# Moving the first eight gate-phase weight sums and the T4 token difference from the Vector engine to GpSimd

A Trainium2 kernel in raw Bass, reviewed for correctness before it was run.

## The reference

~~~python
import jax, jax.numpy as jnp
from jax import lax
import numpy as np
D_MODEL = 1024
BATCH = 1
SEQ = 2048
DEPTH = 1
ATTN_HEADS = 8
ATTN_KV_HEADS = 2
ATTN_HEAD_DIM = 64
ATTN_GROUP = ATTN_HEADS // ATTN_KV_HEADS
WINDOW = 128
ATTN_BLOCK = 128
ROT_DIM = ATTN_HEAD_DIM // 4
ROPE_THETA = 500000.0
ATTN_Q_WIDTH = ATTN_HEADS * ATTN_HEAD_DIM
ATTN_KV_WIDTH = ATTN_KV_HEADS * ATTN_HEAD_DIM
DN_HEADS = 4
DN_KEY_DIM = 128
DN_VAL_DIM = 128
DN_CONV = 4
DN_CHUNK = 64
DN_K_WIDTH = DN_HEADS * DN_KEY_DIM
DN_V_WIDTH = DN_HEADS * DN_VAL_DIM
DN_CONV_DIM = 2 * DN_K_WIDTH + DN_V_WIDTH
MIX_WIDTH = ATTN_Q_WIDTH + DN_V_WIDTH
FFN_HIDDEN = ((-(-8 * D_MODEL // 3) + 255) // 256) * 256
NORM_EPS = 1e-6
IN_SPLIT_SIZES = (ATTN_Q_WIDTH, ATTN_KV_WIDTH, ATTN_KV_WIDTH, DN_CONV_DIM,
                  DN_HEADS, DN_HEADS, DN_V_WIDTH, D_MODEL, D_MODEL)
IN_WIDTH = sum(IN_SPLIT_SIZES)
kernel_name = "hybrid_swa_sink_gdn_swiglu_adaln"
F32 = jnp.float32
def rms_norm(x, gain):
    xf = x.astype(F32)
    y = xf * lax.rsqrt(jnp.mean(xf * xf, axis=-1, keepdims=True) + NORM_EPS)
    return (y * gain.astype(F32)).astype(x.dtype)
def l2_norm(x):
    return x * lax.rsqrt(jnp.sum(x * x, axis=-1, keepdims=True) + NORM_EPS)
def modulate(h, shift, scale):
    return h * (1 + scale[:, None, :]) + shift[:, None, :]
def partial_rope(x, cos, sin):
    half = ROT_DIM // 2
    x1 = x[..., :half].astype(F32)
    x2 = x[..., half:ROT_DIM].astype(F32)
    rot = jnp.concatenate([x1 * cos - x2 * sin, x2 * cos + x1 * sin], axis=-1)
    return jnp.concatenate([rot.astype(x.dtype), x[..., ROT_DIM:]], axis=-1)
def sliding_window_attention(q, k, v, sinks):
    B, S = q.shape[0], q.shape[1]
    nb = S // ATTN_BLOCK
    qb = q.astype(F32).reshape(B, nb, ATTN_BLOCK, ATTN_KV_HEADS, ATTN_GROUP, ATTN_HEAD_DIM)
    def with_prev(t):
        tb = t.astype(F32).reshape(B, nb, ATTN_BLOCK, ATTN_KV_HEADS, ATTN_HEAD_DIM)
        prev = jnp.pad(tb, ((0, 0), (1, 0), (0, 0), (0, 0), (0, 0)))[:, :-1]
        return jnp.concatenate([prev, tb], axis=2)
    kb = with_prev(k)
    vb = with_prev(v)
    s = jnp.einsum('bnqhgd,bnkhd->bnhgqk', qb, kb) * (ATTN_HEAD_DIM ** -0.5)
    qi = jnp.arange(ATTN_BLOCK)[:, None] + ATTN_BLOCK
    kj = jnp.arange(2 * ATTN_BLOCK)[None, :]
    dist = qi - kj
    band = (dist >= 0) & (dist < WINDOW)
    key_pos = jnp.arange(nb)[:, None] * ATTN_BLOCK + kj - ATTN_BLOCK
    valid = band[None] & (key_pos >= 0)[:, None, :]
    s = jnp.where(valid[None, :, None, None], s, -jnp.inf)
    sink = sinks.astype(F32).reshape(ATTN_KV_HEADS, ATTN_GROUP)[None, None, :, :, None, None]
    m = jnp.maximum(jnp.max(s, axis=-1, keepdims=True), sink)
    p = jnp.exp(s - m)
    probs = p / (jnp.sum(p, axis=-1, keepdims=True) + jnp.exp(sink - m))
    o = jnp.einsum('bnhgqk,bnkhd->bnqhgd', probs, vb)
    return o.reshape(B, S, ATTN_Q_WIDTH)
def causal_short_conv(x, w):
    y = lax.conv_general_dilated(x, w, window_strides=(1,), padding=[(DN_CONV - 1, 0)],
                                 dimension_numbers=('NWC', 'WIO', 'NWC'),
                                 feature_group_count=x.shape[-1])
    return jax.nn.silu(y)
def gated_delta_rule(q, k, v, g, beta):
    B, S, H, dk = q.shape
    dv = v.shape[-1]
    n = S // DN_CHUNK
    C = DN_CHUNK
    def chunk(t):
        return t.reshape(B, n, C, H, -1).transpose(0, 1, 3, 2, 4)
    q = chunk(q) * (dk ** -0.5)
    k = chunk(k)
    v = chunk(v)
    g = g.reshape(B, n, C, H).transpose(0, 1, 3, 2)
    beta = beta.reshape(B, n, C, H).transpose(0, 1, 3, 2)
    gc = jnp.cumsum(g, axis=-1)
    incl = jnp.tril(jnp.ones((C, C), dtype=bool))
    strict = jnp.tril(jnp.ones((C, C), dtype=bool), -1)
    decay = jnp.exp(jnp.where(incl, gc[..., :, None] - gc[..., None, :], -jnp.inf))
    kb = k * beta[..., None]
    L = jnp.where(strict, jnp.einsum('bnhid,bnhjd->bnhij', kb, k) * decay, 0.0)
    eye = jnp.eye(C, dtype=F32)
    T = lax.linalg.triangular_solve(L + eye, jnp.broadcast_to(eye, L.shape), left_side=True,
                                    lower=True, unit_diagonal=True)
    u = jnp.einsum('bnhij,bnhjd->bnhid', T, v * beta[..., None])
    w = jnp.einsum('bnhij,bnhjd->bnhid', T, kb * jnp.exp(gc)[..., None])
    a_intra = jnp.einsum('bnhid,bnhjd->bnhij', q, k) * decay
    q_dec = q * jnp.exp(gc)[..., None]
    g_last = gc[..., -1:]
    k_dec = k * jnp.exp(g_last - gc)[..., None]
    chunk_decay = jnp.exp(g_last[..., 0])
    def step(state, xs):
        u_c, w_c, q_c, k_c, a_c, d_c = xs
        v_new = u_c - jnp.einsum('bhcd,bhde->bhce', w_c, state)
        o_c = (jnp.einsum('bhcd,bhde->bhce', q_c, state)
               + jnp.einsum('bhij,bhje->bhie', a_c, v_new))
        state = state * d_c[..., None, None] + jnp.einsum('bhcd,bhce->bhde', k_c, v_new)
        return state, o_c
    xs = (jnp.moveaxis(u, 1, 0), jnp.moveaxis(w, 1, 0), jnp.moveaxis(q_dec, 1, 0),
          jnp.moveaxis(k_dec, 1, 0), jnp.moveaxis(a_intra, 1, 0), jnp.moveaxis(chunk_decay, 1, 0))
    state0 = jnp.zeros((B, H, dk, dv), dtype=F32)
    _, o = lax.scan(step, state0, xs)
    return o.transpose(1, 0, 3, 2, 4).reshape(B, S, H, dv)
def token_mixers(h, positions, w_in, conv_w, q_norm_g, k_norm_g, sinks, a_log, dt_bias,
                 dn_norm_g, w_branch, w_out):
    B, S, _ = h.shape
    split_idx = np.cumsum(IN_SPLIT_SIZES)[:-1].tolist()
    proj = h @ w_in
    aq, ak, av, dn_qkv, dn_b, dn_a, dn_z, gate_a, gate_d = jnp.split(proj, split_idx, axis=-1)
    aq = rms_norm(aq.reshape(B, S, ATTN_HEADS, ATTN_HEAD_DIM), q_norm_g)
    ak = rms_norm(ak.reshape(B, S, ATTN_KV_HEADS, ATTN_HEAD_DIM), k_norm_g)
    av = av.reshape(B, S, ATTN_KV_HEADS, ATTN_HEAD_DIM)
    inv_freq = ROPE_THETA ** (-jnp.arange(0, ROT_DIM, 2, dtype=F32) / ROT_DIM)
    ang = positions.astype(F32)[..., None] * inv_freq
    cos = jnp.cos(ang)[:, :, None, :]
    sin = jnp.sin(ang)[:, :, None, :]
    aq = partial_rope(aq, cos, sin)
    ak = partial_rope(ak, cos, sin)
    o_attn = sliding_window_attention(aq, ak, av, sinks)
    qkv = causal_short_conv(dn_qkv, conv_w)
    dq, dk_, dv_ = jnp.split(qkv, [DN_K_WIDTH, 2 * DN_K_WIDTH], axis=-1)
    dq = l2_norm(dq.reshape(B, S, DN_HEADS, DN_KEY_DIM).astype(F32))
    dk_ = l2_norm(dk_.reshape(B, S, DN_HEADS, DN_KEY_DIM).astype(F32))
    dv_ = dv_.reshape(B, S, DN_HEADS, DN_VAL_DIM).astype(F32)
    beta = jax.nn.sigmoid(dn_b.astype(F32))
    g = -jnp.exp(a_log.astype(F32)) * jax.nn.softplus(dn_a.astype(F32) + dt_bias.astype(F32))
    o_dn = gated_delta_rule(dq, dk_, dv_, g, beta)
    o_dn = rms_norm(o_dn, dn_norm_g) * jax.nn.silu(
        dn_z.astype(F32).reshape(B, S, DN_HEADS, DN_VAL_DIM))
    o_dn = o_dn.reshape(B, S, DN_V_WIDTH)
    y_attn = o_attn.astype(h.dtype) @ w_branch[:ATTN_Q_WIDTH]
    y_dn = o_dn.astype(h.dtype) @ w_branch[ATTN_Q_WIDTH:]
    merged = jax.nn.sigmoid(gate_a) * y_attn + jax.nn.sigmoid(gate_d) * y_dn
    return merged @ w_out
def swiglu(h, w_gate_up, w_down):
    gate, up = jnp.split(h @ w_gate_up, 2, axis=-1)
    return (jax.nn.silu(gate) * up) @ w_down
def setup_inputs(seed: int = 0) -> dict:
    key = jax.random.key(seed)
    ks = jax.random.split(key, 24)
    D = D_MODEL
    def nrm(k, shape, fan_in):
        return jax.random.normal(k, shape, F32) * (fan_in ** -0.5)
    def gain(k, shape):
        return 1.0 + 0.02 * jax.random.normal(k, shape, F32)
    x = jax.random.normal(ks[0], (BATCH, SEQ, D), F32)
    c = jax.random.normal(ks[1], (BATCH, D), F32)
    offset = jax.random.randint(ks[2], (BATCH, 1), 0, 4096, dtype=jnp.int32)
    positions = offset + jnp.arange(SEQ, dtype=jnp.int32)[None, :]
    dt = jnp.exp(jax.random.uniform(ks[13], (DEPTH, DN_HEADS), F32,
                                    jnp.log(0.001), jnp.log(0.1)))
    return {
        "x": x,
        "c": c,
        "positions": positions,
        "ada_w": nrm(ks[3], (DEPTH, D, 6 * D), D),
        "ada_b": 0.01 * jax.random.normal(ks[4], (DEPTH, 6 * D), F32),
        "norm1_g": gain(ks[5], (DEPTH, D)),
        "w_in": nrm(ks[6], (DEPTH, D, IN_WIDTH), D),
        "conv_w": nrm(ks[7], (DEPTH, DN_CONV, 1, DN_CONV_DIM), DN_CONV),
        "q_norm_g": gain(ks[8], (DEPTH, ATTN_HEAD_DIM)),
        "k_norm_g": gain(ks[9], (DEPTH, ATTN_HEAD_DIM)),
        "sinks": 0.5 * jax.random.normal(ks[10], (DEPTH, ATTN_HEADS), F32),
        "a_log": jnp.log(jax.random.uniform(ks[11], (DEPTH, DN_HEADS), F32, 1.0, 16.0)),
        "dt_bias": dt + jnp.log(-jnp.expm1(-dt)),
        "dn_norm_g": gain(ks[12], (DEPTH, DN_VAL_DIM)),
        "w_branch": nrm(ks[14], (DEPTH, MIX_WIDTH, D), ATTN_Q_WIDTH),
        "w_out": nrm(ks[15], (DEPTH, D, D), D),
        "norm2_g": gain(ks[16], (DEPTH, D)),
        "w_gate_up": nrm(ks[17], (DEPTH, D, 2 * FFN_HIDDEN), D),
        "w_down": nrm(ks[18], (DEPTH, FFN_HIDDEN, D), FFN_HIDDEN),
    }
def reference(x, c, positions, ada_w, ada_b, norm1_g, w_in, conv_w, q_norm_g, k_norm_g,
              sinks, a_log, dt_bias, dn_norm_g, w_branch, w_out, norm2_g, w_gate_up, w_down):
    cond = jax.nn.silu(c)
    for l in range(DEPTH):
        mod = cond @ ada_w[l] + ada_b[l]
        shift1, scale1, gate1, shift2, scale2, gate2 = jnp.split(mod, 6, axis=-1)
        h = modulate(rms_norm(x, norm1_g[l]), shift1, scale1)
        x = x + gate1[:, None, :] * token_mixers(
            h, positions, w_in[l], conv_w[l], q_norm_g[l], k_norm_g[l], sinks[l], a_log[l],
            dt_bias[l], dn_norm_g[l], w_branch[l], w_out[l])
        h = modulate(rms_norm(x, norm2_g[l]), shift2, scale2)
        x = x + gate2[:, None, :] * swiglu(h, w_gate_up[l], w_down[l])
    return x
_drawn_inputs = setup_inputs
def setup_inputs(seed=0):
    import zlib
    import numpy as np
    out = dict(_drawn_inputs(seed))
    spreads = {}
    factors = {'ada_b': 3.852,
     'norm1_g': 6.297,
     'q_norm_g': 36.043,
     'k_norm_g': 33.046,
     'sinks': 200.0,
     'dn_norm_g': 22.564,
     'norm2_g': 15.323}
    for name, (base, spread) in spreads.items():
        noise = np.random.default_rng([zlib.crc32(name.encode()), seed]).standard_normal(out[name].shape)
        drawn = base * np.exp(spread * noise) if base else spread * noise
        out[name] = __import__('jax').numpy.asarray(drawn.astype(out[name].dtype))
    for name, factor in factors.items():
        out[name] = (out[name] * factor).astype(out[name].dtype)
    return out
~~~

## The kernel before

This version passed the check below.

Parts that the change does not touch are left out, as marked.

~~~python
import concourse.bass as bass
from concourse import mybir
import numpy as np
P = 128
D = 1024
SEQ = 2048
HEADS, KV_HEADS, HEAD_DIM = 8, 2, 64
GROUP = HEADS // KV_HEADS
ROT = HEAD_DIM // 4
THETA = 500000.0
DN_HEADS, DN_DIM, TAPS = 4, 128, 4
FFN = 2816
EPS = 1e-6
KD = D // P
BLK = 512
NB = SEQ // BLK
NT = BLK // P
QKW = (HEADS + KV_HEADS) * HEAD_DIM
ATW = QKW + KV_HEADS * HEAD_DIM
DNT = 3 * DN_HEADS
NFT = FFN // P
NPAIR = NFT // 2
HALO = TAPS - 1
PAIRS = tuple(i + GROUP * a for i in range(GROUP) for a in range(KV_HEADS))
BASE = 32
NBASE = P // BASE
NC = NT * DN_HEADS
GROUPS = P // 32
GCK = 32 + NC
C_DN = ATW
C_BA = C_DN + DNT * P
C_Z = C_BA + 2 * DN_HEADS
C_GA = C_Z + DN_HEADS * DN_DIM
C_GD = C_GA + D
U_DN = 0
U_AT = U_DN + DNT
U_Z = U_AT + 2 * (ATW // 256)
U_GATE = U_Z + 4
U_BRANCH = U_GATE + 2 * KD
U_OUT = U_BRANCH + KD
U_PER = U_OUT + 8
RING = 3
assert U_PER % RING == 0
UW = 1024
J_BA = 0
J_DN = J_BA + 2
J_AT = J_DN + DNT
J_Z = J_AT + 2 * 3
J_GATE = J_Z + 4
J_BRANCH = J_GATE + 2 * KD
J_OUT = J_BRANCH + 2 * KD
J_PER = J_OUT + 8
assert J_PER % 4 == 0
LAST = NB - 1
N_OPEN, N_DOWN = 0, 4
N_NEXT = (1, 2, 5, 6)
N_OUT = {1: 3, 3: 7}
NORMS = 8
# ... lines 59 to 64 left out
SQUARE_AT = {2: (0,), 3: (1,), 4: (2,), 5: (3,), 6: (4, 5), 7: (6, 7)}
SCALE_AT = {2: (0,), 3: (1, 2), 4: (3, 4), 5: (5, 6), 6: (7,)}
def j_dn(c):
    return J_DN + c if c >= 2 else c
J_BOTH = J_BA + 2
# ... lines 70 to 81 left out
UNITS, BANKS = sequence()
# ... lines 83 to 94 left out
LAST_USE, HALVES = last_uses()
ADA_FIRST, ADA_TURNS = 4, 12
ADA_PIECE = (2, 0, 3, 1) + tuple(range(4, 12))
ADA_ROWS = (0, 1, 2, 3)
ADA_SUMS = (4, 5, 6, 7, 8, 9, 10, 11)
ADA_BUFFER = (0, 1, 2, 3, 0, 1, 0, 1, 0, 1, 0, 1)
ADA_LANDED = (16, 16, 16, 16, 48, 48, 80, 80, 112, 112, 144, 144)
ADA_BANK = (2, 3, 2, 3, 2, 2, 2, 2, 2, 2, 2, 2)
ADA_ISSUE = {4: (0,), 6: (1,), 18: (2,), 20: (3,)}
# ... lines 104 to 111 left out
GATE_ORDER = gate_order()
GATE_AT = {step: n for n, step in enumerate(GATE_ORDER)}
N_GATE = len(GATE_ORDER)
DOWN_PRODUCTS = (1, 2, 6, 5, 7, 3, 4)
DOWN_ORDER = [(p, kk) for p in DOWN_PRODUCTS for kk in range(NPAIR)]
N_DOWN_STEPS = len(DOWN_ORDER)
N_STEPS = N_GATE + N_DOWN_STEPS
assert N_GATE == 7 * NFT and N_STEPS == 231
SUMMED = [p in (3, 5, 6, 7) for _, p in GATE_ORDER] + [p in (3, 6, 7) for p, _ in DOWN_ORDER]
N_SUMS = sum(SUMMED)
PARTS, W_AHEAD, T_RING = 6, 3, 5
HIDDEN_AT = {1: 0, 2: 1, 3: 2, 5: 3, 6: 4, 7: 5, 4: 6}
FW = 512
# ... lines 125 to 139 left out
ACT_TASKS, SUM_TASKS = act_tasks(), sum_tasks()
# ... lines 141 to 145 left out
def layer_program(nc, x, cond, pos, ada_w, ada_bc, g1, g2, qkg, sinks, a_log, dt_bias, conv_w,
                  dn_g, w_ba_cols, wstream, wgate, wdown, out):
    fp32, fp32r, i8, i32 = mybir.dt.float32, mybir.dt.float32r, mybir.dt.int8, mybir.dt.int32
    ALU, ACT, AX = mybir.AluOpType, mybir.ActivationFunctionType, mybir.AxisListType
# ... lines 150 to 206 left out
    HW = [P, DN_HEADS, P]
# ... lines 208 to 249 left out
    WQ = NPAIR * FW * 4
# ... lines 251 to 272 left out
    fw_hi = [at(f"fw_hi{k}", [P, FW], fp32r, place_hi + 2048 * k)[0] for k in range(PARTS)]
    fw_lo = [at(f"fw_lo{k}", [P, FW], fp32r, place_lo + 2048 * k)[0] for k in range(PARTS)]
    ident = sb("ident", [P, P])
    tri = sb("tri", [P, P])
# ... lines 277 to 311 left out
    TH = [P, NT, DN_HEADS]
# ... lines 313 to 322 left out
    d_bias = sb("d_bias", [P, 4])
    w_sa1 = sb("w_sa1", [P, FW])
    w_sa = (w_sa0, w_sa1)
    NPOS = SEQ // P
    pos_i, o = at("pos_i", [P, NPOS], i32, place_pos)
# ... lines 328 to 331 left out
    park_nt, park_at, park_kd, park_vr, image_t, image_u = [
        nc.dram_tensor(f"scratch_{n}", (P, NC, P), fp32, kind="Internal").ap()
        for n in ("nt", "at", "kd", "vr", "t", "u")]
    park_x = [nc.dram_tensor(f"scratch_x{b}", (P, KD, BLK), fp32, kind="Internal").ap() for b in range(NB)]
    park_t = [nc.dram_tensor(f"scratch_hid{k}", (NPAIR, P, 7, BLK), fp32, kind="Internal").ap() for k in range(NB // 2)]
    gb = nc.alloc_psum_tensor("gb", [P, 4 * 512], fp32)
    mb = nc.alloc_psum_tensor("mb", [P, 4 * 512], fp32)
# ... lines 339 to 366 left out
    def sig(name, per, before=0):
        return Signal(nc.alloc_semaphore(name), per, before)
    w_loaded = [nc.alloc_semaphore(f"w_loaded{s}") for s in range(RING)]
# ... lines 370 to 375 left out
    def root_of(which):
        return mb[:, 0:512] if which in N_OUT.values() else mb[:, 512:1024]
    def gate_raw(b, v):
        return raw_last if v % 4 == 3 else w_raw[(U_PER * (b + 1) + v % 4) % RING]
    def part_slot(b, n):
        r = n + W_AHEAD
        return 2 * ((U_PER * (b + 1) + r // 2 - 1) % RING) + r % 2
    def raw_slot(m):
        return (m + 1) % 6
    def weight_part(b, n):
        if n < N_GATE:
            i, p = GATE_ORDER[n]
            if p in (1, 2):
                return gate_raw(b, 2 * i)[:, (p - 1) * FW:p * FW]
            if p == 4:
                return gate_raw(b, 2 * i + 1)[:, FW:2 * FW]
            return (w_sa if p in (5, 3) else w_sb)[i % 2][:, :]
        p, kk = DOWN_ORDER[n - N_GATE]
        if p in (1, 2, 4):
# ... lines 395 to 404 left out
    a_evac, v_evac = nc.alloc_semaphore("a_evac"), nc.alloc_semaphore("v_evac")
# ... lines 406 to 408 left out
    n_added, n_stat, n_ms, n_pow, n_spread = [
        nc.alloc_semaphore(f"n_{s}") for s in ("added", "stat", "ms", "pow", "spread")]
    x_loaded = nc.alloc_semaphore("x_loaded")
# ... lines 412 to 425 left out
        sig(s, NT) for s in ("tok_turned", "d_sq", "d_ssq", "d_root", "vr_ready", "kd_ready", "masked", "gram", "decays",
                             "f_ready", "q_decayed")]
    parked = [sig(f"parked{k}", 128) for k in range(2)]
    gathered, imaged_t, imaged_u, first_t, first_u = [
        sig(s, 16 * NBASE) for s in ("gathered", "imaged_t", "imaged_u", "first_t", "first_u")]
    begun, inverted, transposed = sig("begun", 1), sig("inverted", 1), sig("transposed", 1)
    summed = sig("summed", 2 * NT)
    tri_loaded = [sig(f"tri_loaded{k}", 96) for k in range(2)]
    vr_loaded, ak_loaded = sig("vr_loaded", 64), sig("ak_loaded", 128)
    x_prod, x_ready, y_prod, t_merged, ks_prod, r_ready, x2_prod, x2_ready, up_prod, u_merged = [
        sig(s, NT) for s in ("x_prod", "x_ready", "y_prod", "t_merged", "ks_prod", "r_ready", "x2_prod", "x2_ready",
                             "up_prod", "u_merged")]
    z_prod, v_ready, kv_prod, s_ready = (sig("z_prod", NT), sig("v_ready", NT), sig("kv_prod", NT), sig("s_ready", NT, 1))
    o_sq, o_ssq, o_rstd, o_ready, o_turned, dn_saved = [
        sig(s, NT) for s in ("o_sq", "o_ssq", "o_rstd", "o_ready", "o_turned", "dn_saved")]
    oT_high, oT_ready = sig("oT_high", 2), sig("oT_ready", 2)
    gate_open, mg_full, mg_high, mg_ready = [sig(s, KD) for s in ("gate_open", "mg_full", "mg_high", "mg_ready")]
    p_sum, p_high, p_ready, p_used = (sig("p_sum", N_SUMS), sig("p_high", N_STEPS), sig("p_ready", N_STEPS),
                                      sig("p_used", N_STEPS))
    gate_acts, gate_sums = sig("gate_acts", len(ACT_TASKS)), sig("gate_sums", len(SUM_TASKS))
    spill_ready = sig("spill_ready", NPAIR)
    tk_raw, tk_high, tk_ready = sig("tk_raw", 12), sig("tk_high", 20), sig("tk_ready", 20)
    raw_in = [nc.alloc_semaphore(f"raw_in{k}") for k in range(6)]
    slots = [sum(raw_slot(step) == k for step in range(N_DOWN_STEPS)) for k in range(6)]
    gate_loads = [16 * (2 * NFT // 4) if k < 4 else 0 for k in range(6)]
    f_loaded = [Signal(raw_in[k], gate_loads[k] + 16 * slots[k]) for k in range(4)]
    t_loaded = [Signal(raw_in[k], gate_loads[k] + 16 * slots[k], gate_loads[k]) for k in range(6)]
    t_high, t_ready = sig("t_high", N_DOWN_STEPS), sig("t_ready", N_DOWN_STEPS)
    d_evac, d_last = sig("d_evac", 28), sig("d_last", 3)
    consts_in, cond_in, pool_set, pos_in, picks_set, picks_summed, w_ba_in = [
        nc.alloc_semaphore(s) for s in ("consts_in", "cond_in", "pool_set", "pos_in", "picks_set", "picks_summed", "w_ba_in")]
    ada_in = [nc.alloc_semaphore(f"ada_in{k}") for k in range(4)]
    c_silu, ada_rows, ada_kept, ada_done, ada_prod, ada_read, ang_done, sin_done, nea_exp = [
        nc.alloc_semaphore(s) for s in ("c_silu", "ada_rows", "ada_kept", "ada_done", "ada_prod", "ada_read", "ang_done",
                                        "sin_done", "nea_exp")]
    zeroed = nc.alloc_semaphore("zeroed")
    ada_half = [nc.alloc_semaphore(f"ada_half{k}") for k in range(4)]
    x_half = nc.alloc_semaphore("x_half")
    alone = nc.alloc_semaphore("alone")
    N_CONSTS, N_COND = 6, 4
    wq_first = [Signal(ada_half[k], 16, 16) for k in range(3)]
    wq_in = {1: Signal(ada_half[3], 48, 16), 2: Signal(x_half, 48, 16), 3: Signal(pos_in, 48, 16)}
    xd_in = [Signal(ada_in[k], 16, (144, 144, 16, 16)[k]) for k in range(4)]
# ... lines 469 to 476 left out
    with nc.Block() as block:
        @block.sync
        def _(sp):
# ... lines 480 to 494 left out
            load_piece(0)
            sp.dma_start(xs[:, first_half, :], x_t[0, :, first_half, :]).then_inc(x_half, 16)
            sp.dma_start(xs[:, last_half, :], x_t[0, :, last_half, :]).then_inc(x_loaded, 16)
            load_piece(1)
            load_unit_at_once(0)
# ... lines 500 to 508 left out
            def load_later(turn):
                former = [t for t in range(turn) if ADA_BUFFER[t] == ADA_BUFFER[turn]]
                if former and former[-1] in ADA_ROWS:
                    sp.wait_ge(ada_rows, ADA_ROWS.index(former[-1]) + 1)
                elif former:
                    sp.wait_ge(ada_done, ADA_SUMS.index(former[-1]) + 1)
                if turn in (8, 9):
# ... lines 516 to 566 left out
            for b in range(NB):
                for u in range(U_PER):
# ... lines 569 to 599 left out
                    if u in (U_BRANCH + 3, U_BRANCH + 4):
# ... lines 601 to 605 left out
                        for k in (0, 2):
                            part = slice(4 * (u - U_BRANCH - 3) + k, 4 * (u - U_BRANCH - 3) + k + 2)
                            sp.dma_start(xs[:, part, :], source[:, part, :]).then_inc(x_loaded, 16)
                    if b == 0 and u == U_DN + 9:
                        clear_images()
# ... lines 611 to 617 left out
                def load_raw(v):
                    sp.dma_start(gate_raw(b, v)[:, :], wgate[v]).then_inc(f_loaded[v % 4].sem, 16)
                for i in range(NFT):
                    for v in (2 * i, 2 * i + 1):
                        if v < 3:
                            sp.wait_ge(w_ready.sem, w_ready.at(b, U_OUT + 6 + v))
                        elif v == 3:
                            sp.wait_ge(dn_saved.sem, dn_saved.at(b, NT))
                        else:
                            sp.wait_ge(p_ready.sem, p_ready.at(be, GATE_AT[i - 2, 4 if v % 2 else 7] + 1))
                        load_raw(v)
                    if i % 2 and i >= 3:
# ... lines 630 to 641 left out
                def load_residual(k):
                    side, first = ((0, 0), (1, 0), (1, 4), (0, 4))[k]
                    part = slice(first, first + 4)
                    sp.dma_start(xd[:, side, part, :], park_x[b - 1 + side][:, part, :]).then_inc(xd_in[k].sem, 16)
                sp.wait_ge(p_used.sem, p_used.at(be, GATE_AT[NFT - 1, 1] + 1))
                load_down(0, 0)
                sp.wait_ge(p_ready.sem, p_ready.at(be, GATE_AT[NFT - 2, 4] + 1))
                for step in range(N_DOWN_STEPS):
                    if step == 0:
                        sp.wait_ge(spilled.sem, spilled.at(be, 16 * (NPAIR - 1)))
                    if step == 2:
                        sp.wait_ge(p_used.sem, p_used.at(be, GATE_AT[NFT - 1, 2] + 1))
                        load_down(0, 1)
                    if step == 3:
                        sp.wait_ge(p_ready.sem, p_ready.at(be, N_GATE))
                    if step == NPAIR - 1:
                        sp.wait_ge(spilled.sem, spilled.at(be, 16 * NPAIR))
# ... lines 659 to 675 left out
                    if step == 61 and b < LAST:
                        sp.wait_ge(p_ready.sem, p_ready.at(be, N_GATE + 55))
                        for k in (0, 2, 4, 6):
                            sp.dma_start(xs_d[:, k:k + 2, :], x_t[b + 1, :, k:k + 2, :]).then_inc(x_loaded, 16)
# ... lines 680 to 683 left out
        def _(pool):
            pool.memset(tri[:, :], 1.0)
            pool.memset(gtm[:, :], 1.0)
            pool.memset(ones[:, :], 1.0)
            pool.memset(ident[:, :], 1.0)
            pool.memset(minus_half[:, :], -0.5)
            pool.memset(plus_half[:, :], 0.5)
            pool.memset(minus_one[:, :], -1.0)
            pool.memset(of_32[:, :], 1.0 / 32)
            pool.memset(neg_first[:, :], -1e30)
            pool.memset(m_prev[:, :], 1)
            pool.memset(halo[:, :, :], 0.0)
            pool.memset(state[:, :, :], 0.0)
            pool.memset(v_prev[:, :], 0.0)
            pool.memset(kT[1][:, :], 0.0)
            pool.drain()
            def keep(ap, pattern, base, mult, op=ALU.is_ge):
                pool.affine_select(out=ap, in_=ap, compare_op=op, fill=0.0, base=base, pattern=pattern,
                                   channel_multiplier=mult)
            keep(ident[:, :], [[-1, P]], 0, 1, ALU.is_equal)
            keep(tri[:, :], [[1, P]], 0, -1)
            keep(gtm[:, :], [[-1, P]], -1, 1)
            keep(m_prev[:, :], [[1, P]], -1, -1)
            pool.drain().then_inc(pool_set, 1)
            def power(dst, src, width, ready, value, done):
                pool.wait_ge(ready.sem, value)
                pool.tensor_tensor(dst, src, minus_half[:, 0:width], ALU.pow).then_inc(done.sem, 1)
            def norm_power(which):
                pool.wait_ge(n_ms, which + 1)
                pool.tensor_tensor(n_rs[:, :], n_ss[:, :], minus_half[:, 0:NT], ALU.pow).then_inc(n_pow, 1)
            norm_power(N_OPEN)
            for b in range(NB):
                def key_root(t):
                    pool.wait_ge(d_ssq.sem, d_ssq.at(b, t + 1))
                    pool.tensor_tensor(d_rt[:, :], d_ss[:, 4:8], plus_half[:, :], ALU.pow).then_inc(d_root.sem, 1)
                def attention_power(t):
                    power(a_rs[:, :], a_ss[:, :], HEADS + KV_HEADS, at_ssq, at_ssq.at(b, t + 1), at_rstd)
                for t in range(NT):
                    key_root(t)
                def invert_sum(t, g):
                    a_sum = a_sm[:, 4 * g:4 * g + 4]
                    pool.wait_ge(exped.sem, exped.at(b, 2 * t + g + 1))
                    pool.tensor_tensor(a_sum, a_sum, minus_one[:, :], ALU.pow).then_inc(summed.sem, 1)
                def out_power(c):
                    power(o_rs[:, :], o_ss[:, :], DN_HEADS, o_ssq, o_ssq.at(b, c + 1), o_rstd)
                attention_power(0)
                for t in range(NT):
                    invert_sum(t, 0)
                    invert_sum(t, 1)
                    if t < 2:
                        attention_power(t + 1)
                    if t == 1:
                        attention_power(3)
                    if t >= 2:
                        out_power(t - 2)
                for c in (2, 3):
                    out_power(c)
                norm_power(N_NEXT[b])
                if b % 2:
                    norm_power(N_OUT[b])
                if b == 1:
                    norm_power(N_DOWN)
        @block.scalar
        def _(act):
            act.wait_ge(cond_in, 16 * N_COND)
            act.activation(cs[:, :], cs[:, :], ACT.Silu).then_inc(c_silu, 1)
            def unit_used(b, u):
                g = b * U_PER + u
                if g >= 0:
                    which, n = LAST_USE[g]
                    signal = full if which == "full" else half_done
                    act.wait_ge(signal.sem, signal.at(0, n))
            def split(b, u):
                s = slot(b, u)
                if b * U_PER + u >= NB * U_PER:
                    return
                act.wait_ge(w_loaded[s], 16 * ((b * U_PER + u) // RING + 1))
                unit_used(b, u - RING)
                if b == 2 and u < RING:
                    act.wait_ge(p_used.sem, p_used.at(0, (229, 231, 227)[u]))
                act.activation(w_hi[s][:, :], w_raw[s][:, :], ACT.Copy).then_inc(w_high.sem, 1)
            def norm_squares(which, k, x_tile):
# ... lines 766 to 772 left out
            def norm_high(which, k):
                mod, source = (1, xs[:, k, :]) if which in (2, 6) else (0, nf[:, k % 2, :])
                act.wait_ge(n_scaled.sem, n_scaled.at(which, k + 1))
                act.activation(h_hi[:, k, :], source, ACT.Identity, bias=mod_b[:, mod, k:k + 1]).then_inc(n_high.sem, 1)
# ... lines 777 to 780 left out
            def high(b, n):
# ... lines 782 to 786 left out
                if n < N_GATE:
                    i, p = GATE_ORDER[n]
                    if p in (1, 4):
                        v = 2 * i + (p == 4)
                        act.wait_ge(f_loaded[v % 4].sem, f_loaded[v % 4].at(be, 16 * (v // 4 + 1)))
                else:
                    p, kk = DOWN_ORDER[n - N_GATE]
                    if p == 1:
                        if kk in (0, 2, 6):
                            act.wait_ge(wq_first[(0, 2, 6).index(kk)].sem, wq_first[(0, 2, 6).index(kk)].at(be, 16))
                    elif kk == 0 and p in (2, 4):
                        act.wait_ge(wq_in[1 if p == 2 else 3].sem, wq_in[1 if p == 2 else 3].at(be, 48))
                if SUMMED[n]:
                    act.wait_ge(p_sum.sem, p_sum.at(be, sums_upto(n)))
                act.activation(fw_hi[part_slot(b, n)][:, :], weight_part(b, n), ACT.Copy).then_inc(p_high.sem, 1)
            def token_high(b, step):
                be, k = b // 2, raw_slot(step)
                act.wait_ge(t_loaded[k].sem, t_loaded[k].at(be, 16 * (step // 6 + 1)))
                if step < T_RING:
                    act.wait_ge(p_used.sem, p_used.at(be, GATE_AT[NFT - 1, 6 if step < 2 else 3] + 1))
                else:
                    act.wait_ge(p_used.sem, p_used.at(be, N_GATE + step - T_RING + 1))
                act.activation(td_hi[step % T_RING][:, :], td_raw[k][:, :], ACT.Copy).then_inc(t_high.sem, 1)
            def keep_product(be, i, p):
                k, kept, taken = {1: (0, "snap1", "c11"), 5: (1, "snap5", "c22"), 6: (2, "snap2", "c12")}[p]
                act.wait_ge(p_used.sem, p_used.at(be, GATE_AT[i, p] + 1))
                if i >= 2:
                    act.wait_ge(gate_sums.sem, gate_sums.at(be, SUM_TASKS[i - 2, taken]))
                act.activation(snap[k][i % 2][:, :], bank_of(i, p), ACT.Copy).then_inc(gate_acts.sem, 1)
            def open_gate(be, i, side):
                act.wait_ge(gate_sums.sem, gate_sums.at(be, SUM_TASKS[i, ("c11", "c12")[side]]))
                act.activation(c_sum[side][i % 2][:, :], c_sum[side][i % 2][:, :], ACT.Silu).then_inc(gate_acts.sem, 1)
            def after_step(b, n):
                i, p = GATE_ORDER[n]
                if p in (1, 5, 6):
                    keep_product(b // 2, i, p)
                if p == 6:
                    open_gate(b // 2, i, 0)
                if p == 7:
                    open_gate(b // 2, i, 1)
            def tile_high(be, which, k):
                raw = {5: k + 1, 6: 5 + k, 2: 8, 3: 8, 4: 9 + k}[which]
                act.wait_ge(tk_raw.sem, tk_raw.at(be, raw))
                if which in (2, 6, 3):
                    hi, source = {2: (b22_hi, x1[:, 4 + k, :]), 6: (t2_hi, xs[:, k, :]), 3: (t3_hi, x1[:, k, :])}[which]
                    bias = d_bias[:, k:k + 1] if which == 3 else mod_b[:, 1, 4 + k:5 + k]
                    act.activation(hi[:, k, :], source, ACT.Identity, bias=bias).then_inc(tk_high.sem, 1)
                else:
                    hi, source = {5: (t1_hi, t_tmp[k % 2][:, :]), 4: (t4_hi, xs[:, 4 + k, :])}[which]
                    act.activation(hi[:, k, :], source, ACT.Copy).then_inc(tk_high.sem, 1)
            def store_quarter(b, k):
                be = b // 2
                side, first, done = ((0, 0, 8), (1, 0, 24), (1, 4, 20), (0, 4, 28))[k]
                for c in range(2):
                    part = slice(first + 2 * c, first + 2 * c + 2)
                    act.wait_ge(d_evac.sem, d_evac.at(be, done - 2 + 2 * c))
                    act.dma_start(out_t[b - 1 + side, :, part, :], xd[:, side, part, :]).then_inc(out_stored[k].sem, 16)
            act.wait_ge(pool_set, 1)
            act.activation(ident_r[:, :], ident[:, :], ACT.Copy)
            act.activation(above[:, :], gtm[:, :], ACT.Copy, scale=-1e30)
            act.wait_ge(picks_summed, 1)
            act.activation(rows_of[:, :, :], of_tile[0:GCK, 0, :].unsqueeze(2).to_broadcast([GCK, NT, P]), ACT.Copy
                           ).then_inc(picks_set, 1)
            def keep_rows(turn):
                act.wait_ge(ada_rows, ADA_ROWS.index(turn) + 1)
# ... lines 852 to 856 left out
            for k in range(KD):
                if k == 4:
                    act.wait_ge(x_loaded, 16)
                norm_squares(N_OPEN, k, xs[:, k, :])
            act.wait_ge(ang_done, 2)
            act.activation(sinb[:, :, :], ang_r[:, :, :], ACT.Sin).then_inc(sin_done, 1)
# ... lines 863 to 1180 left out
        def _(dve):
            TWO_PI = 2 * np.pi
            T1, T2 = 6.25, 17.0 / 512.0
            T3 = TWO_PI - T1 - T2
            HALF = ROT // 2
            freq = (np.float32(THETA) ** (-np.arange(0, ROT, 2, dtype=np.float32) / np.float32(ROT))).astype(np.float32)
            MAGIC = float(1.5 * 2 ** 23)
# ... lines 1188 to 1232 left out
            def norm_low(which, k):
                mod, source = (1, xs[:, k, :]) if which in (2, 6) else (0, nf[:, k % 2, :])
                dve.wait_ge(n_high.sem, n_high.at(rank_of(which), k + 1))
                dve.scalar_tensor_tensor(h_lo[:, k, :], source, mod_b[:, mod, k:k + 1], h_hi[:, k, :].bitcast(fp32),
                                         ALU.add, ALU.subtract).then_inc(n_ready.sem, 1)
            dve.wait_ge(pool_set, 1)
            dve.memset(g_wide[:, :], 0.0)
# ... lines 1240 to 1309 left out
            def low(b, n):
                be, k = b // 2, part_slot(b, n)
                dve.wait_ge(p_high.sem, p_high.at(be, n + 1))
                dve.tensor_tensor(fw_lo[k][:, :], weight_part(b, n), fw_hi[k][:, :].bitcast(fp32), ALU.subtract
                                  ).then_inc(p_ready.sem, 1)
            def weight_sum(b, n):
                be = b // 2
                if not SUMMED[n]:
# ... lines 1318 to 1320 left out
                if n < N_GATE:
                    i, p = GATE_ORDER[n]
                    gate, up = gate_raw(b, 2 * i), gate_raw(b, 2 * i + 1)
                    if p == 5:
                        v = 2 * i + 1
                        dve.wait_ge(f_loaded[v % 4].sem, f_loaded[v % 4].at(be, 16 * (v // 4 + 1)))
                        last = dve.tensor_tensor(out, up[:, 0:FW], up[:, FW:], ALU.add)
                    elif p == 6:
# ... lines 1329 to 1333 left out
                else:
# ... lines 1335 to 1346 left out
                    else:
                        dve.tensor_tensor(out, a12, a11, ALU.add)
                        dve.drain()
                        last = dve.tensor_tensor(out, out, sd[:, kk, :], ALU.subtract)
                last.then_inc(p_sum.sem, 1)
            def token_low(b, step):
                dve.wait_ge(t_high.sem, t_high.at(b // 2, step + 1))
                k = step % T_RING
                dve.tensor_tensor(td_lo[k][:, :], td_raw[raw_slot(step)][:, :], td_hi[k][:, :].bitcast(fp32), ALU.subtract
                                  ).then_inc(t_ready.sem, 1)
            def tile_low(be, which, k):
                place = (5, 6, 2, 3, 4).index(which)
                dve.wait_ge(tk_high.sem, tk_high.at(be, 4 * place + k + 1))
                if which in (2, 6, 3):
                    lo, hi, source = {2: (b22_lo, b22_hi, x1[:, 4 + k, :]), 6: (t2_lo, t2_hi, xs[:, k, :]),
# ... lines 1362 to 1365 left out
                else:
                    lo, hi, source = {5: (t1_lo, t1_hi, t_tmp[k % 2][:, :]), 4: (t4_lo, t4_hi, xs[:, 4 + k, :])}[which]
                    last = dve.tensor_tensor(lo[:, k, :], source, hi[:, k, :].bitcast(fp32), ALU.subtract)
                last.then_inc(tk_ready.sem, 1)
            def hidden_sums(be, q):
                b11, b21, b22, t1, t2, t3, t4, b12 = [spill[:, k, :] for k in range(8)]
# ... lines 1372 to 1376 left out
                dve.drain()
                dve.tensor_tensor(t4, b21, t2, ALU.subtract).then_inc(spill_ready.sem, 1)
            def add_down(be, p):
                first = 4 * DOWN_PRODUCTS.index(p)
# ... lines 1381 to 1421 left out
            NH = HEADS + KV_HEADS
# ... lines 1423 to 1453 left out
            for b in range(NB):
# ... lines 1455 to 1487 left out
                def gates_4():
                    dve.wait_ge(g_cp.sem, g_cp.at(b, 1))
                    dve.tensor_scalar(g_ngc[:, :, :], gcs[:, 0], -1.0, None, ALU.mult)
                    dve.tensor_tensor(g_r[:, :, :], gcs[:, 1], gcs[:, 0], ALU.subtract).then_inc(g_diff.sem, 1)
                    dve.wait_ge(gc_rows.sem, gc_rows.at(b, 1))
                    dve.tensor_tensor(gc_full[:, :, :], m(2)[0:GCK, 0:1, :].to_broadcast([GCK, DN_HEADS, P]),
# ... lines 1494 to 1722 left out
                dve.wait_ge(oT_high.sem, oT_high.at(b, 1))
                dve.tensor_tensor(oA_lo[:, :, :], oT[:, 0:4, :], oA_hi[:, :, :].bitcast(fp32), ALU.subtract
                                  ).then_inc(oT_ready.sem, 1)
                split_gate(14)
# ... lines 1727 to 1733 left out
                dve.wait_ge(oT_high.sem, oT_high.at(b, 2))
                dve.tensor_tensor(oD_lo[:, :, :], oT[:, 4:8, :], oD_hi[:, :, :].bitcast(fp32), ALU.subtract
                                  ).then_inc(oT_ready.sem, 1)
                for i in range(KD + 1):
# ... lines 1738 to 1747 left out
                    if i:
                        dve.wait_ge(mg_high.sem, mg_high.at(b, i))
                        dve.tensor_tensor(mg_lo[:, i - 1, :], br_m[(i - 1) % 2][:, :], mg_hi[:, i - 1, :].bitcast(fp32),
                                          ALU.subtract).then_inc(mg_ready.sem, 1)
                    for k in SQUARE_AT.get(i - 1, ()):
                        if k:
# ... lines 1754 to 1763 left out
                for i in range(KD):
# ... lines 1765 to 1767 left out
                    if i < KD - 1:
                        while waiting:
                            norm_low(N_NEXT[b], waiting.pop(0))
                        for k in SCALE_AT.get(i, ()):
                            norm_scale(N_NEXT[b], k, xs[:, k, :])
                            waiting.append(k)
                    if b % 2 and i > 1:
                        norm_add(N_OUT[b], i - 1)
                    if i < 5 or (b % 2 == 0 and i < 7):
                        split(b, U_OUT + i + 3)
                    elif b % 2 and i == 5:
                        low(b, 0)
                    elif b % 2 and i == 6:
                        low(b, 1)
                        low(b, 2)
                while waiting:
                    norm_low(N_NEXT[b], waiting.pop(0))
                if b % 2 == 0:
                    continue
                be, which = b // 2, N_OUT[b]
                if b == 1:
                    dve.tensor_tensor(d_bias[:, :], mod_b[:, 1, 4:8], mod_b[:, 1, 0:4], ALU.subtract)
                low(b, 3)
                norm_mean(which)
                weight_sum(b, 4)
                weight_sum(b, 5)
                low(b, 4)
                low(b, 5)
                dve.wait_ge(stored.sem, stored.at(b + 1, 0))
                for k in range(5):
                    if k < 4:
                        norm_scale(which, k, x1[:, k, :])
                        dve.drain()
                        dve.tensor_tensor(t_tmp[k % 2][:, :], x1[:, k, :], xs[:, k, :], ALU.subtract).then_inc(tk_raw.sem, 1)
                    if k:
                        tile_low(be, 5, k - 1)
                weight_sum(b, 6)
                weight_sum(b, 7)
                low(b, 6)
                low(b, 7)
                for k in range(5):
                    if k < 4:
                        norm_scale(which, 4 + k, x1[:, 4 + k, :])
                        dve.drain()
                        dve.tensor_tensor(x1[:, k, :], x1[:, 4 + k, :], x1[:, k, :], ALU.subtract)
                        dve.drain()
                        dve.tensor_tensor(xs[:, k, :], x1[:, k, :], xs[:, k, :], ALU.add).then_inc(tk_raw.sem, 1)
                    if k:
                        tile_low(be, 6, k - 1)
                weight_sum(b, 8)
                weight_sum(b, 9)
                low(b, 8)
                low(b, 9)
                for k in range(4):
                    tile_low(be, 2, k)
                weight_sum(b, 10)
                weight_sum(b, 11)
                low(b, 10)
                low(b, 11)
                for k in range(4):
                    tile_low(be, 3, k)
                low(b, 12)
                low(b, 13)
                for k in range(5):
                    if k < 4:
                        dve.tensor_tensor(xs[:, 4 + k, :], xs[:, 4 + k, :], xs[:, k, :], ALU.subtract).then_inc(tk_raw.sem, 1)
                    if k:
                        tile_low(be, 4, k - 1)
                for n in (2, 3, 8, 9, 10, 11):
                    after_step(b, n)
                weight_sum(b, 15)
                seen = 12
                for n in range(14, N_STEPS):
                    for k in range(seen, n - (PARTS if n < N_GATE else T_RING) + 1):
                        after_step(b, k)
                        seen = k + 1
                    step = n - N_GATE
                    if b < LAST and step == 72:
                        norm_mean(N_DOWN)
                    low(b, n)
                    if step >= 0:
                        token_low(b, step)
                    if n + 2 < N_STEPS:
                        weight_sum(b, n + 2)
                    if b < LAST and 60 < step < 60 + KD:
                        norm_add(N_DOWN, step - 60)
                    if b < LAST and step >= 74:
                        for k in ((0, 1), (2, 3), tuple(range(4, KD + 1)))[step - 74]:
                            if k < KD:
# ... lines 1857 to 1866 left out
        def _(pe):
# ... lines 1868 to 1929 left out
            def free_bank(b, j):
                g = b * J_PER + j - 4
                if b == 2 and j < 4:
                    pe.wait_ge(d_evac.sem, d_evac.at(0, 25 + j))
                elif g >= 0:
                    pe.wait_ge(a_evac if BANKS[g] == "A" else v_evac, emptied(0, g + 1, BANKS[g]))
            def by_feature(b, u, j, hi, lo, kk=range(KD), first=0, count=None):
# ... lines 1937 to 1982 left out
            def gate_bank_free(b, i, p):
                be = b // 2
                if p == 1 and i < 2:
                    pe.wait_ge(s_ready.sem, s_ready.at(b, NT))
                    pe.wait_ge(dn_saved.sem, dn_saved.at(b, NT))
                elif p in (1, 2, 5) and i >= 2:
                    pe.wait_ge(gate_sums.sem, gate_sums.at(be, SUM_TASKS[i - 2, {1: "hid", 2: "c11", 5: "c12"}[p]]))
                elif p in (2, 5):
                    pe.wait_ge(v_evac, emptied(b, J_OUT + (5 if p == 2 else 7) + i, "V"))
                elif p in (6, 3, 7):
                    pe.wait_ge(gate_acts.sem, gate_acts.at(be, ACT_TASKS[i, {6: "snap1", 3: "snap5", 7: "snap2"}[p]]))
                else:
                    pe.wait_ge(gate_sums.sem, gate_sums.at(be, SUM_TASKS[i, "c22"]))
            def gate_product(b, n, k):
                i, p = GATE_ORDER[n]
                if k == 0:
                    pe.wait_ge(p_ready.sem, p_ready.at(b // 2, n + 1))
                    gate_bank_free(b, i, p)
                hi, lo, first = {1: (h_hi, h_lo, 0), 2: (h_hi, h_lo, 4), 3: (b22_hi, b22_lo, 0), 4: (t4_hi, t4_lo, 0),
# ... lines 2002 to 2012 left out
            for b in range(NB):
# ... lines 2014 to 2328 left out
                for place in range(5):
                    for k in range(4):
                        pe.wait_ge(tk_ready.sem, tk_ready.at(be, 4 * place + k + 1))
                        gate_product(b, 4 + 2 * place, k)
                        gate_product(b, 5 + 2 * place, k)
                for n in range(14, N_GATE):
                    if n == N_GATE - 1:
                        pe.wait_ge(p_ready.sem, p_ready.at(be, N_GATE + 1))
                        pe.wait_ge(t_ready.sem, t_ready.at(be, 1))
                        pe.wait_ge(gate_sums.sem, gate_sums.at(be, SUM_TASKS[NFT - 1, "c12"]))
# ... lines 2339 to 2342 left out
                for n in range(N_GATE, N_STEPS):
                    step = n - N_GATE
                    p, kk = DOWN_ORDER[step]
                    pe.wait_ge(p_ready.sem, p_ready.at(be, n + 1))
                    pe.wait_ge(t_ready.sem, t_ready.at(be, step + 1))
                    if kk == 0 and p == 1:
# ... lines 2349 to 2368 left out
def kernel(x, c, positions, ada_w, ada_b, norm1_g, w_in, conv_w, q_norm_g, k_norm_g, sinks, a_log, dt_bias,
# ... lines 2370 to 2414 left out
    for name, a in ins.items():
        a = arr(a)
        arrays[f"in_{name}"] = a
        args.append(nc.dram_tensor(f"in_{name}", a.shape, mybir.dt.from_np(a.dtype), kind="ExternalInput").ap())
    args.append(nc.dram_tensor("out_0", (NB, KD, P, BLK), mybir.dt.float32, kind="ExternalOutput").ap())
# ... lines 2420 to 2423 left out
~~~

## The change

At the start of each gate phase the Vector engine is the busy engine: it scales tokens, builds the difference tiles, splits high and low parts, and also forms the weight sums of steps 4 to 11. The change hands those eight sums and the four `xs[:, 4 + k, :] - xs[:, k, :]` differences to GpSimd, which is idle after `norm_power(N_OUT[b])`. `p_sum` keeps its counting, and a new semaphore `t4_raw` reports the GpSimd differences, so `tk_raw` shrinks from 12 to 8 per pair of blocks. The Vector engine is expected to feed the TensorEngine sooner.

~~~diff
--- before.py
+++ after.py
@@ -443,9 +443,9 @@
     p_sum, p_high, p_ready, p_used = (sig("p_sum", N_SUMS), sig("p_high", N_STEPS), sig("p_ready", N_STEPS),
                                       sig("p_used", N_STEPS))
     gate_acts, gate_sums = sig("gate_acts", len(ACT_TASKS)), sig("gate_sums", len(SUM_TASKS))
     spill_ready = sig("spill_ready", NPAIR)
-    tk_raw, tk_high, tk_ready = sig("tk_raw", 12), sig("tk_high", 20), sig("tk_ready", 20)
+    tk_raw, t4_raw, tk_high, tk_ready = sig("tk_raw", 8), sig("t4_raw", 4), sig("tk_high", 20), sig("tk_ready", 20)
     raw_in = [nc.alloc_semaphore(f"raw_in{k}") for k in range(6)]
     slots = [sum(raw_slot(step) == k for step in range(N_DOWN_STEPS)) for k in range(6)]
     gate_loads = [16 * (2 * NFT // 4) if k < 4 else 0 for k in range(6)]
     f_loaded = [Signal(raw_in[k], gate_loads[k] + 16 * slots[k]) for k in range(4)]
@@ -725,8 +725,37 @@
                     pool.wait_ge(exped.sem, exped.at(b, 2 * t + g + 1))
                     pool.tensor_tensor(a_sum, a_sum, minus_one[:, :], ALU.pow).then_inc(summed.sem, 1)
                 def out_power(c):
                     power(o_rs[:, :], o_ss[:, :], DN_HEADS, o_ssq, o_ssq.at(b, c + 1), o_rstd)
+                def first_sum(b, n):
+                    be = b // 2
+                    i, p = GATE_ORDER[n]
+                    gate, up = gate_raw(b, 2 * i), gate_raw(b, 2 * i + 1)
+                    out = weight_part(b, n)
+                    if p == 5:
+                        v = 2 * i + 1
+                        pool.wait_ge(f_loaded[v % 4].sem, f_loaded[v % 4].at(be, 16 * (v // 4 + 1)))
+                        last = pool.tensor_tensor(out, up[:, 0:FW], up[:, FW:], ALU.add)
+                    elif p == 6:
+                        last = pool.tensor_tensor(out, w_sa[i][:, :], gate[:, 0:FW], ALU.subtract)
+                    elif p == 3:
+                        pool.wait_ge(p_ready.sem, p_ready.at(be, GATE_AT[i, 5] + 1))
+                        last = pool.tensor_tensor(out, gate[:, FW:], w_sb[i][:, :], ALU.subtract)
+                    else:
+                        pool.wait_ge(p_ready.sem, p_ready.at(be, GATE_AT[i, 6] + 1))
+                        last = pool.tensor_tensor(out, gate[:, 0:FW], up[:, 0:FW], ALU.subtract)
+                    last.then_inc(p_sum.sem, 1)
+                def first_sums(b):
+                    be = b // 2
+                    for v in (0, 2):
+                        pool.wait_ge(f_loaded[v].sem, f_loaded[v].at(be, 16))
+                    for n in range(4, 12):
+                        if n in (6, 8):
+                            pool.drain()
+                        first_sum(b, n)
+                    for k in range(4):
+                        pool.wait_ge(tk_ready.sem, tk_ready.at(be, 4 + k + 1))
+                        pool.tensor_tensor(xs[:, 4 + k, :], xs[:, 4 + k, :], xs[:, k, :], ALU.subtract).then_inc(t4_raw.sem, 1)
                 attention_power(0)
                 for t in range(NT):
                     invert_sum(t, 0)
                     invert_sum(t, 1)
@@ -740,8 +769,9 @@
                     out_power(c)
                 norm_power(N_NEXT[b])
                 if b % 2:
                     norm_power(N_OUT[b])
+                    first_sums(b)
                 if b == 1:
                     norm_power(N_DOWN)
         @block.scalar
         def _(act):
@@ -824,10 +854,12 @@
                     open_gate(b // 2, i, 0)
                 if p == 7:
                     open_gate(b // 2, i, 1)
             def tile_high(be, which, k):
-                raw = {5: k + 1, 6: 5 + k, 2: 8, 3: 8, 4: 9 + k}[which]
+                raw = {5: k + 1, 6: 5 + k, 2: 8, 3: 8, 4: 8}[which]
                 act.wait_ge(tk_raw.sem, tk_raw.at(be, raw))
+                if which == 4:
+                    act.wait_ge(t4_raw.sem, t4_raw.at(be, k + 1))
                 if which in (2, 6, 3):
                     hi, source = {2: (b22_hi, x1[:, 4 + k, :]), 6: (t2_hi, xs[:, k, :]), 3: (t3_hi, x1[:, k, :])}[which]
                     bias = d_bias[:, k:k + 1] if which == 3 else mod_b[:, 1, 4 + k:5 + k]
                     act.activation(hi[:, k, :], source, ACT.Identity, bias=bias).then_inc(tk_high.sem, 1)
@@ -1788,10 +1820,8 @@
                 if b == 1:
                     dve.tensor_tensor(d_bias[:, :], mod_b[:, 1, 4:8], mod_b[:, 1, 0:4], ALU.subtract)
                 low(b, 3)
                 norm_mean(which)
-                weight_sum(b, 4)
-                weight_sum(b, 5)
                 low(b, 4)
                 low(b, 5)
                 dve.wait_ge(stored.sem, stored.at(b + 1, 0))
                 for k in range(5):
@@ -1800,10 +1830,8 @@
                         dve.drain()
                         dve.tensor_tensor(t_tmp[k % 2][:, :], x1[:, k, :], xs[:, k, :], ALU.subtract).then_inc(tk_raw.sem, 1)
                     if k:
                         tile_low(be, 5, k - 1)
-                weight_sum(b, 6)
-                weight_sum(b, 7)
                 low(b, 6)
                 low(b, 7)
                 for k in range(5):
                     if k < 4:
@@ -1813,27 +1841,20 @@
                         dve.drain()
                         dve.tensor_tensor(xs[:, k, :], x1[:, k, :], xs[:, k, :], ALU.add).then_inc(tk_raw.sem, 1)
                     if k:
                         tile_low(be, 6, k - 1)
-                weight_sum(b, 8)
-                weight_sum(b, 9)
                 low(b, 8)
                 low(b, 9)
                 for k in range(4):
                     tile_low(be, 2, k)
-                weight_sum(b, 10)
-                weight_sum(b, 11)
                 low(b, 10)
                 low(b, 11)
                 for k in range(4):
                     tile_low(be, 3, k)
                 low(b, 12)
                 low(b, 13)
-                for k in range(5):
-                    if k < 4:
-                        dve.tensor_tensor(xs[:, 4 + k, :], xs[:, 4 + k, :], xs[:, k, :], ALU.subtract).then_inc(tk_raw.sem, 1)
-                    if k:
-                        tile_low(be, 4, k - 1)
+                for k in range(4):
+                    tile_low(be, 4, k)
                 for n in (2, 3, 8, 9, 10, 11):
                     after_step(b, n)
                 weight_sum(b, 15)
                 seen = 12
~~~

## The check

The check is the build for the chip, then a run in the instruction-level simulator with its race detector on. The run must end, and the outputs must be finite and agree with the reference within bounds. The ways it can end:

A. it passes
B. a data race: two accesses to the same memory (SBUF, PSUM or DRAM) that nothing orders, a PSUM bank conflict among them
C. a semaphore race: a wait that different increments can meet, or an increment or clear that is not ordered with a wait and can change what the wait sees
D. deadlock or hang: instructions wait on each other for ever, whether the build finds the cycle, the simulator stops, or the run times out
E. NaN or inf turns up in an output or on the way
F. wrong values: finite, but they differ from the reference by more than the check allows
G. a read of memory that was never written or still holds another tile's data, or an access out of bounds
H. the build refuses the kernel: no space, an operand or instruction that the hardware rules do not allow, or a check of the builder such as low-precision accumulation
I. the chip stops the program with an error

## The review, before the run

**Step order.** The tile places `(5, 6, 2, 3, 4)` and `gate_product(b, 4 + 2 * place, k)` put p=5 at steps 4 and 5, p=6 at 6 and 7, p=3 at 8 and 9, p=7 at 10 and 11, and p=4 at 12 and 13. `first_sum` has a branch for each summed product. Its formulas fit the Winograd sums: A21+A22, S1−A11, A12−S2, A11−A21.

**Start point.** `first_sums(b)` follows `norm_power(N_OUT[b])`, which waits for `n_ms`. The Vector engine raises `n_ms` in `norm_mean(which)`, exactly where `weight_sum(b, 4)` stood. Earlier users of `w_sa` and `w_sb`, including those of the previous pair of blocks, are therefore ordered before the first GpSimd write.

**Raw weights.** GpSimd waits for loads v=0 and v=2 up front, and for v=1 and v=3 in the p=5 branch, each at 16. Reload v=4 needs `p_ready` 11, v=5 needs 13, v=6 needs 12 and v=7 needs 14. Those counts require GpSimd's sums 10 and 11, so no raw buffer is replaced under GpSimd. No later load can meet these waits either. Step 12 on the Vector engine still gets v=1 through the ScalarE wait for p=4.

**`w_sa`, `w_sb`, read after write.** Step 6 reads what step 4 wrote, and step 8 reads what step 6 wrote. `if n in (6, 8): pool.drain()` covers both, and the i=1 twins 7 and 9.

**`w_sa`, `w_sb`, overwrites.**
- Step 8 overwrites `w_sa[0]`. It waits for `p_ready` 5, so the high and low splits of step 4 are over, and the drain covers step 6's own read.
- Step 10 overwrites `w_sb[0]` after `p_ready` 7.
- The one pair without a drain is step 8 reading `w_sb[0]` and step 10 writing it. Both are GpSimd instructions in program order, with step 9 between them, and elementwise on the same partitions. By the Trainium skill's GPSIMD page each core keeps its own 16 partitions and takes instructions in turn, so the read precedes the write.

**`p_sum`.** GpSimd makes increments 1 to 8 of each pair of blocks. The Vector engine's ninth is `weight_sum(b, 15)`. It comes after `low(b, 11)`, which needs `p_high` 12, which needs `p_sum` 8. The next pair's GpSimd increments follow `n_ms`, after all Vector work of the previous pair. The two incrementing engines never overlap.

**`tk_raw`, `t4_raw`.** The Vector engine raises `tk_raw` 4+4=8 times and GpSimd raises `t4_raw` 4 times, matching `sig("tk_raw", 8)` and `sig("t4_raw", 4)`. `tile_high` waits for raw values up to 8, and for `k + 1` on `t4_raw`.

**`xs`.** GpSimd waits for `tk_ready` 5+k, which is `tile_low(be, 6, k)`, so T2 in `xs[:, k, :]` is final. `xs[:, 4+k, :]` was last read by `norm_high` and `norm_low`, long finished. The T1, T2, B22 and T3 loops touch only `xs[:, 0:4]` and `x1`. Readers of the result are ordered through `t4_raw`, then `tk_high`. The next `xs_d` load waits for `p_ready` far later. The `stored` wait guards `x1`, which GpSimd does not touch.

**Deadlock.** Every GpSimd wait names something that preceded the moved work in the old Vector order. Sum 8 needs low 4, sum 10 needs low 6, and T4 needs tile 6. None of these waits on a later GpSimd step. `norm_power(N_DOWN)` comes after `first_sums` and is fed only at down step 72.

**Legality and numerics.** The operands are SBUF tiles; no PSUM is involved. Add and subtract are the same operations, and the T4 bias still cancels.

**Least trusted.** `w_sb` is now first written right after `n_ms`, before the spread of the norm and the `stored` wait. If its placement, which is not shown, shares bytes with a buffer used in that window, that is a race. The undrained step 8 to step 10 pair comes next. One more semaphore in a program that already reuses several is a small build risk.

Chances: A 78%, B 9%, C 2%, D 2%, E 1%, F 2%, G 1%, H 4%, I 1%.

Forecast: A

## The result

The version failed with a data race.

~~~text
RaceCondition: Single-core race (core 0)
WRITE(w_sb0_95) without proper synchronization with prior op READ(w_sb0_95) which is Pool instruction #72, but this WRITE is only synchronized with Pool instructions through #71.
Prior Instruction I-1808 :  PL TensorTensor wait:S[p_ready]>=5 out=[dt.float32@w_sa0_101_set:[[512, 128], [1, 512]]] in=[dt.float32@w_raw0_49_set+512:[[1024, 128], [1, 512]], dt.float32@w_sb0_95_set:[[512, 128], [1, 512]]] op=AluOpType.subtract  update:S[p_sum]++1
Current Instruction I-1812 :  PL TensorTensor wait:S[p_ready]>=7 out=[dt.float32@w_sb0_95_set:[[512, 128], [1, 512]]] in=[dt.float32@w_raw0_49_set:[[1024, 128], [1, 512]], dt.float32@w_raw1_50_set:[[1024, 128], [1, 512]]] op=AluOpType.subtract  update:S[p_sum]++1
~~~

## The repair

A later version passed the same check. Against the failing version:

~~~diff
--- before.py
+++ after.py
@@ -743,23 +743,23 @@
                     else:
                         pool.wait_ge(p_ready.sem, p_ready.at(be, GATE_AT[i, 6] + 1))
                         last = pool.tensor_tensor(out, gate[:, 0:FW], up[:, 0:FW], ALU.subtract)
                     last.then_inc(p_sum.sem, 1)
                 def first_sums(b):
                     be = b // 2
                     for v in (0, 2):
                         pool.wait_ge(f_loaded[v].sem, f_loaded[v].at(be, 16))
                     for n in range(4, 12):
-                        if n in (6, 8):
+                        if n in (6, 8, 10):
                             pool.drain()
                         first_sum(b, n)
                     for k in range(4):
-                        pool.wait_ge(tk_ready.sem, tk_ready.at(be, 4 + k + 1))
+                        pool.wait_ge(tk_raw.sem, tk_raw.at(be, 4 + k + 1))
                         pool.tensor_tensor(xs[:, 4 + k, :], xs[:, 4 + k, :], xs[:, k, :], ALU.subtract).then_inc(t4_raw.sem, 1)
                 attention_power(0)
                 for t in range(NT):
                     invert_sum(t, 0)
                     invert_sum(t, 1)
                     if t < 2:
                         attention_power(t + 1)
                     if t == 1:
                         attention_power(3)
@@ -1848,18 +1848,19 @@
                     tile_low(be, 2, k)
                 low(b, 10)
                 low(b, 11)
                 for k in range(4):
                     tile_low(be, 3, k)
                 low(b, 12)
                 low(b, 13)
                 for k in range(4):
                     tile_low(be, 4, k)
+                dve.drain()
                 for n in (2, 3, 8, 9, 10, 11):
                     after_step(b, n)
                 weight_sum(b, 15)
                 seen = 12
                 for n in range(14, N_STEPS):
                     for k in range(seen, n - (PARTS if n < N_GATE else T_RING) + 1):
                         after_step(b, k)
                         seen = k + 1
                     step = n - N_GATE
~~~

## Which parts matter

Each of these was run through the same check:

- only the part of the repair at lines 752 to 752 (from `if n in (6, 8):`) of the failing version: failed with a data race ("RaceCondition: Single-core race (core 0) / WRITE(c_sum00_88) without proper synchronization with prior op READ(x1_84) which is DVE instruction #1116, but this WRITE is only synchronized with DVE instructions through #1107. / Prior Instruction I-8964 : DVE TensorScalarPtr wait:S[tk_high]>=13 out=[dt.float32r@t3_lo_62_set:[[2048, 128], [1, 512]]] in=[dt.float32@x1_84_set:[[4096, 128], [1, 512]], dt.float32@d_bias_263_set:[[4, 128], [1, 1]], dt.float32@t3_hi_61_set:[[2048, 128], [1, 512]]] op0=AluOpType.add reverse0=False op1=AluOpType.subtract reverse1=Fal")
- only the part of the repair at lines 756 to 756 (from `pool.wait_ge(tk_ready.sem, tk_ready.at(be, 4 + k + 1))`) of the failing version: failed with a data race, as before
- only the part of the repair at lines 1857 to 1857 (from `for n in (2, 3, 8, 9, 10, 11):`) of the failing version: failed with a data race, as before
- the repair without its part at lines 752 to 752 (from `if n in (6, 8):`) of the failing version: failed with a data race, as before
- the repair without its part at lines 756 to 756 (from `pool.wait_ge(tk_ready.sem, tk_ready.at(be, 4 + k + 1))`) of the failing version: passed the check
- the repair without its part at lines 1857 to 1857 (from `for n in (2, 3, 8, 9, 10, 11):`) of the failing version: failed with a data race ("RaceCondition: Single-core race (core 0) / WRITE(c_sum00_88) without proper synchronization with prior op READ(x1_84) which is DVE instruction #1116, but this WRITE is only synchronized with DVE instructions through #1107. / Prior Instruction I-8964 : DVE TensorScalarPtr wait:S[tk_high]>=13 out=[dt.float32r@t3_lo_62_set:[[2048, 128], [1, 512]]] in=[dt.float32@x1_84_set:[[4096, 128], [1, 512]], dt.float32@d_bias_263_set:[[4, 128], [1, 1]], dt.float32@t3_hi_61_set:[[2048, 128], [1, 512]]] op0=AluOpType.add reverse0=False op1=AluOpType.subtract reverse1=Fal")

## Why

**The fault.** `weight_part` gives p=5 and p=3 the tile `w_sa[i % 2]`, and p=6 and p=7 the tile `w_sb[i % 2]`. In `first_sums`, steps 6 and 7 write `w_sb[0]` and `w_sb[1]`. Steps 8 and 9 read them (`gate[:, FW:], w_sb[i][:, :]`), and steps 10 and 11 write them again. `if n in (6, 8):` drains before 6 and 8 and not before 10, so nothing the detector accepts puts step 8's read before step 10's write.

The message identifies both instructions. I-1808 waits for `p_ready` 5, which is `GATE_AT[0, 5] + 1`. It reads `gate[:, FW:]` and `w_sb[0]`, so it is step 8 with i=0. I-1812 waits for `p_ready` 7, which is `GATE_AT[0, 6] + 1`, and writes `w_sb[0]`, so it is step 10.

Step 10's wait is too early to help. `p_ready` 7 comes from `low(b, 6)`, which waits for `p_high` 7. The ScalarE split behind that waits for `p_sum` at 3, because steps 4, 5 and 6 are summed. That reports GpSimd only through step 6. The drain before step 8 covers everything ahead of it, hence "through #71", with step 8 as #72. Steps 9 and 11 are the same pair on `w_sb[1]`.

The old code was safe for reasons that left with the move: `weight_sum` begins with `dve.drain()`, and a wait covered the pair too. Between `weight_sum(b, 8)` and `weight_sum(b, 10)` the Vector engine ran `low(b, 8)`. That waited for `p_high` 9, hence for the `p_sum` increment of step 8 itself. Through ScalarE too, the Vector engine was so told that its own read was complete.

**A second fault behind the first.** With only the line 752 part, the run fails on `c_sum00` against a read of `x1`. The reader waits for `tk_high` 13 = 4·3+0+1, which is `tile_low(be, 3, 0)`. The detector treats `c_sum00` and `x1` as the same memory.

Formerly the Vector engine's T4 subtractions stood after the T3 lows and raised `tk_raw` 9 to 12. ScalarE waited for those, and `tile_low(be, 4, k)` waited for ScalarE. That loop told the Vector engine that its T3 reads were done. The change made GpSimd raise `t4_raw` instead, which removed the loop.

**The repair.**
- `if n in (6, 8, 10):` removes the reported race. Without it the run fails as before, and with it alone the run moves on to the second race.
- `dve.drain()` before the `after_step` loop removes the second race. Without it the `c_sum00` report appears, and alone it leaves the first race in place.
- Waiting on `tk_raw` instead of `tk_ready` before the T4 subtractions is needed for neither. The repair without it passes. It only lets GpSimd start the subtraction once T2 is written rather than once T2's low part is made.

The two drains add real ordering on the engines concerned, so they cure the missing order and do not merely hide it.

**Not settled.** "Through #1107" fits `tile_low(be, 6, 3)` if each Vector call from there to the T3 low is one instruction. The report is cut off before the writing instruction, which is taken here to be a Vector `after_step`; the route by which it learned of #1107 is not shown, and the number is the same with either GpSimd wait. Letting step 10 wait for `p_ready` at `GATE_AT[i, 3] + 1` should also close the first race; not run.

## On a chip

Probably only the checker objects to the reported pair: the Trainium skill's GPSIMD page says a core works on its own 16 partitions and begins the next instruction after its share of the last, and both steps are elementwise over the same partitions. That is inference from the page and the code. The pages report no measurement of this write after read, nor of the second one on the Vector engine.

## The review in hindsight

The review found the exact pair, judged it ordered, and listed it second under its least trusted points. It wrote: "The one pair without a drain is step 8 reading `w_sb[0]` and step 10 writing it", then concluded "so the read precedes the write" from how GpSimd cores take instructions on silicon. The check includes a race detector, and it was assumed without checking that program order on one engine satisfies it.

The code argued against that assumption. `pool.drain()` separates dependent GpSimd instructions inside `first_sums` itself, and the Vector engine code drains between several of its dependent operations, though there mostly for a read after a write. Working step 10's wait back, `p_ready` 7 to `p_high` 7 to `p_sum` 3, would have shown that it stops at step 6.

The review checked the inputs, overwrites and readers of the moved work. It did not ask which orders the removed Vector instructions had supplied: `tk_raw` 9 to 12 carried the T3 reads back to the Vector engine. The overlap of `c_sum` with `x1` lies in omitted lines, so that second race could not be fully derived.

## What to carry to other kernels

When work moves to another engine, list every tile it reads and later rewrites, and check for each pair, write after read included, which drain on the shared engine or which wait reaching the reader's own completion orders it; here program order on one engine did not satisfy the detector. Work each wait back to the last instruction it proves complete. Then look at what stayed behind: a removed instruction may have closed a loop through another engine that told its old engine its earlier reads were done. An argument about silicon does not answer a checker that asks for synchronisation.
